# A change to a kernel

A Trainium2 kernel in Tile for eight cores. Each change is traced through the code before it is run; then its result is given, and at the end why.

## The inputs

From the reference program:

~~~python
D_MODEL = 1024
BATCH = 1
SEQ = 1024
DEPTH = 2
HEAD_DIM = 64
ROPE_THETA = 10000.0
EPS = 1e-6
N_MIXERS = 2
DIL_GROUPS = ((128, 1), (512, 4), (2048, 16))
N_DIL_GROUPS = len(DIL_GROUPS)
DIL_HEADS = D_MODEL // HEAD_DIM
DIL_WIDTH = DIL_HEADS * HEAD_DIM
DIL_IN = 3 * N_DIL_GROUPS * DIL_WIDTH + DIL_WIDTH
DIFF_HEADS = D_MODEL // HEAD_DIM // 2
DIFF_QK_DIM = HEAD_DIM
DIFF_V_DIM = 2 * HEAD_DIM
DIFF_WIDTH = DIFF_HEADS * DIFF_V_DIM
DIFF_QK_WIDTH = 2 * DIFF_HEADS * DIFF_QK_DIM
DIFF_IN = 2 * DIFF_QK_WIDTH + 2 * DIFF_WIDTH
Q_BLOCK = 128
N_DIL_LAYERS = (DEPTH + 1) // 2
N_DIFF_LAYERS = DEPTH // 2
kernel_name = "hybrid_dilated_diff_attention_trunk"
_drawn_inputs = setup_float32
def setup_float32(seed: int = 0) -> dict:
    key = jax.random.key(0)
    ks = jax.random.split(key, 12)
    f32 = jnp.float32
    x = jax.random.normal(ks[0], (BATCH, SEQ, D_MODEL), f32)
    norm_pre = 1.0 + 0.05 * jax.random.normal(ks[1], (DEPTH, D_MODEL), f32)
    norm_post = 1.0 + 0.05 * jax.random.normal(ks[2], (DEPTH, D_MODEL), f32)
    dil_w_in = jax.random.normal(ks[3], (N_DIL_LAYERS, D_MODEL, DIL_IN), f32) * D_MODEL ** -0.5
    dil_w_out = jax.random.normal(ks[4], (N_DIL_LAYERS, DIL_WIDTH, D_MODEL), f32) * DIL_WIDTH ** -0.5
    diff_w_in = jax.random.normal(ks[5], (N_DIFF_LAYERS, D_MODEL, DIFF_IN), f32) * D_MODEL ** -0.5
    diff_w_out = jax.random.normal(ks[6], (N_DIFF_LAYERS, DIFF_WIDTH, D_MODEL), f32) * DIFF_WIDTH ** -0.5
    diff_lambda_q1 = 0.1 * jax.random.normal(ks[7], (N_DIFF_LAYERS, DIFF_QK_DIM), f32)
    diff_lambda_k1 = 0.1 * jax.random.normal(ks[8], (N_DIFF_LAYERS, DIFF_QK_DIM), f32)
    diff_lambda_q2 = 0.1 * jax.random.normal(ks[9], (N_DIFF_LAYERS, DIFF_QK_DIM), f32)
    diff_lambda_k2 = 0.1 * jax.random.normal(ks[10], (N_DIFF_LAYERS, DIFF_QK_DIM), f32)
    diff_subln = 1.0 + 0.05 * jax.random.normal(ks[11], (N_DIFF_LAYERS, DIFF_V_DIM), f32)
    return {"x": x, "norm_pre": norm_pre, "norm_post": norm_post,
            "dil_w_in": dil_w_in, "dil_w_out": dil_w_out,
            "diff_w_in": diff_w_in, "diff_w_out": diff_w_out,
            "diff_lambda_q1": diff_lambda_q1, "diff_lambda_k1": diff_lambda_k1,
            "diff_lambda_q2": diff_lambda_q2, "diff_lambda_k2": diff_lambda_k2,
            "diff_subln": diff_subln}
def setup_float32(seed=0):
    import zlib
    import numpy as np
    out = dict(_drawn_inputs(seed))
    spreads = {}
    factors = {'diff_lambda_q2': 23.962,
     'diff_lambda_k2': 46.168,
     'diff_lambda_q1': 8.0,
     'diff_lambda_k1': 8.0}
    for name, (base, spread) in spreads.items():
        noise = np.random.default_rng([zlib.crc32(name.encode()), seed]).standard_normal(out[name].shape)
        drawn = base * np.exp(spread * noise) if base else spread * noise
        out[name] = __import__('jax').numpy.asarray(drawn.astype(out[name].dtype))
    for name, factor in factors.items():
        out[name] = (out[name] * factor).astype(out[name].dtype)
    return out
def setup_inputs():
    return {k: jnp.asarray(v).astype(jnp.bfloat16) for k, v in setup_float32(0).items()}
~~~

## The kernel

This version passes the check below.

~~~python
import heapq
import math
import numpy as np
import ml_dtypes
import concourse.bass as bass
from concourse import mybir
BF = mybir.dt.bfloat16
F32 = mybir.dt.float32
AF = mybir.ActivationFunctionType
ALU = mybir.AluOpType
EPS = 1e-6
GROUPS = [list(range(8))]
LAMBDA_INIT = 0.8 - 0.6 * math.exp(-0.3)
SCALE = 0.125
SQ_MAX = 1.845e19
MS_MAX = 3.4028235e38 / 256.0
def input_shard_spec():
    return {}
def _tables():
    f = 10000.0 ** (-np.arange(0, 64, 2, dtype=np.float32) / 64.0)
    pos = np.arange(1024, dtype=np.float32)
    ang = (f[:, None] * pos[None, :]).astype(np.float32)
    p = np.arange(128)
    cos = np.cos(ang)[p % 32]
    sin = np.sin(ang)[p % 32] * np.where((p % 64) < 32, -1.0, 1.0)[:, None]
    rope = np.stack([cos, sin], 1)
    own = np.zeros((8, 128, 2, 128), np.float32)
    for c in range(8):
        tok = np.concatenate([256 * q + 32 * c + np.arange(32) for q in range(4)])
        own[c] = rope[:, :, tok]
    k = p[:, None]
    q = p[None, :]
    m = np.zeros((128, 4, 128), np.float32)
    m[:, 0] = k <= q
    m[:, 1] = k >= q
    m[:, 2] = (k % 4 == q % 4) & (k // 4 <= q // 4)
    m[:, 3] = k % 4 == q % 4
    ident = np.eye(128, dtype=np.float32)
    swap = np.zeros((128, 128), np.float32)
    swap[p, p ^ 32] = 1.0
    fold = ((k % 32) == (q % 32)).astype(np.float32)
    sel = np.zeros((4, 128), np.float32)
    sel[p // 32, p] = 1.0
    hl = np.zeros((8, 4, 128), np.float32)
    for b in range(4):
        hl[b, b] = hl[4 + b, b] = 1.0
    return rope, own, m, ident, swap, fold, sel, hl
class Net:
    def __init__(self, tc, ins, out):
        self.tc, self.nc, self.ins, self.out = tc, tc.nc, ins, out
        self.now, self.queue, self.seq, self.busy, self.done = 0.0, [], 0, False, set()
    def defer(self, delay, fn, *args):
        self.seq += 1
        heapq.heappush(self.queue, (self.now + delay, self.seq, fn, args))
    def pop(self):
        due, _, fn, args = heapq.heappop(self.queue)
        self.now = max(self.now, due)
        self.busy = True
        fn(*args)
        self.busy = False
    def tick(self, us):
        self.now += us
        if not self.busy:
            while self.queue and self.queue[0][0] <= self.now:
                self.pop()
    def need(self, key):
        assert not self.busy
        while key not in self.done:
            self.pop()
    def flush(self):
        while self.queue:
            self.pop()
    def rstd(self, src_ap, n, tag):
        nc, sm = self.nc, self.small
        v = sm.tile([128, n], F32, tag="rs_v" + tag, bufs=2, name="rs_v")
        self.rstd_ins = nc.vector.tensor_scalar_add(v[:], src_ap, EPS)
        r = sm.tile([128, n], F32, tag="rs_r" + tag, bufs=2, name="rs_r")
        nc.gpsimd.tensor_tensor(r[:], v[:], self.mhalf[:, 0:n], op=ALU.pow)
        return r
    def pt_tile(self, shape, name):
        return self.big.tile(shape, BF, tag="pT", bufs=12, name=name)
    def slot(self, name):
        return self.big.tile([128, 1024], BF, tag="U", bufs=42, name=name)
    def pj(self):
        return self.ps.tile([128, 512], F32, tag="pj", bufs=6, name="pj")
    def pjb(self, shape):
        return self.ps.tile(shape, BF, tag="pj", bufs=6, name="pjb")
    def prologue(self):
        nc, tc, ins = self.nc, self.tc, self.ins
        rope, own, m, ident, swap, fold, sel, hl = _tables()
        b16 = ml_dtypes.bfloat16
        con, big = self.con, self.big
        t = lambda a, n: nc.inline_tensor(np.ascontiguousarray(a), name=n)
        d_rope = t(rope.reshape(128, 2048).astype(b16), "c_rope")
        d_own = t(own.reshape(1024, 256).astype(b16), "c_own")
        d_mask = t(m.reshape(128, 512).astype(b16), "c_mask")
        d_idsw = t(np.concatenate([ident, swap], 1).astype(b16), "c_idsw")
        d_fold = t(fold.astype(np.float32), "c_fold")
        d_sel = t(sel.astype(b16), "c_sel")
        d_hl = t(hl.reshape(8, 512).astype(b16), "c_hl")
        self.x = [None] * 8
        xv = ins["x"][0].rearrange("(t p) d -> p t d", p=128)
        def load_x(tt):
            self.x[tt] = self.slot("x%d" % tt)
            nc.sync.dma_start(self.x[tt][:], xv[:, tt, :])
        load_x(0)
        self.idsw = con.tile([128, 256], BF, name="idsw")
        self.ident, self.swap = self.idsw[:, 0:128], self.idsw[:, 128:256]
        nc.sync.dma_start(self.idsw[:], d_idsw[:])
        load_x(1)
        rows = con.tile([8, 128], BF, name="rows")
        self.hl = con.tile([8, 4, 128], BF, name="hl")
        nc.sync.dma_start(rows[0:8, :], ins["norm_pre"][0].rearrange("(k p) -> k p", p=128))
        pid = nc.sync.partition_id()
        self.w0 = {}
        wv = ins["dil_w_in"][0].rearrange("(k p) c -> p k c", p=128)
        colbase = {"gate": 9216}
        for g in range(3):
            colbase["q%d" % g] = 1024 * g
            colbase["k%d" % g] = 3072 + 1024 * g
            colbase["v%d" % g] = 6144 + 1024 * g
        def load_w0(name):
            w = self.slot("w0" + name)[:].rearrange("p (k c) -> p k c", k=8)
            self.w0[name] = w
            nc.sync.dma_start(w, wv[:, :, bass.ds(pid * 128 + colbase[name], 128)])
        load_x(2)
        load_x(3)
        load_w0("v0")
        nc.sync.dma_start(self.hl[:], d_hl[:].rearrange("k (b e) -> k b e", b=4))
        load_w0("k0")
        self.rope = con.tile([128, 2, 1024], BF, name="rope")
        nc.sync.dma_start(self.rope[:, :, 0:512], d_rope[:].rearrange("p (a t) -> p a t", a=2)[:, :, 0:512])
        load_w0("q0")
        self.mask = con.tile([128, 4, 128], BF, name="mask")
        nc.sync.dma_start(self.mask[:], d_mask[:].rearrange("p (a t) -> p a t", a=4))
        for n in ("v1", "k1", "q1", "v2"):
            load_w0(n)
        load_x(4)
        load_x(5)
        load_w0("k2")
        load_x(6)
        load_w0("q2")
        load_x(7)
        load_w0("gate")
        nc.sync.dma_start(self.rope[:, :, 512:1024], d_rope[:].rearrange("p (a t) -> p a t", a=2)[:, :, 512:1024])
        row1 = con.tile([1, 128], BF, name="row1")
        nc.sync.dma_start(row1[:], ins["diff_subln"][0:1, :])
        self.row1 = row1
        self.own = con.tile([128, 2, 128], BF, name="own")
        nc.sync.dma_start(self.own[:], d_own[bass.ds(pid * 128, 128), :].rearrange("p (a t) -> p a t", a=2))
        self.xr = con.tile([128, 4, 256], BF, name="xr")
        xo = ins["x"][0].rearrange("(q c t) (j e) -> c j t q e", q=4, c=8, t=32, j=4)
        for j in range(4):
            nc.sync.dma_start(self.xr[32 * j:32 * j + 32], xo[bass.ds(pid, 1), j, :, :, :].rearrange("o t q e -> (o t) q e"))
        brow = con.tile([4, 3, 256], BF, name="brow")
        for i, v in enumerate((ins["norm_post"][0], ins["norm_pre"][1], ins["norm_post"][1])):
            nc.sync.dma_start(brow[:, i, :], v.rearrange("(j e) -> j e", j=4))
        sel_t = con.tile([4, 128], BF, name="sel")
        nc.sync.dma_start(sel_t[:], d_sel[:])
        self.fold = con.tile([128, 128], F32, name="fold")
        nc.sync.dma_start(self.fold[:], d_fold[:])
        lrow = con.tile([1, 4, 64], BF, name="lrow")
        for i, n in enumerate(("diff_lambda_q1", "diff_lambda_k1", "diff_lambda_q2", "diff_lambda_k2")):
            nc.sync.dma_start(lrow[:, i, :], ins[n][0:1, :])
        wov = ins["dil_w_out"][0].rearrange("(k p) c -> p k c", p=128)
        self.wo0 = []
        for r in range(8):
            self.wo0.append(self.slot("wo0_%d" % r))
            nc.sync.dma_start(self.wo0[r][:], wov[:, r, :])
        self.ones = con.tile([1, 128], BF, name="ones")
        nc.vector.memset(self.ones[:], 1.0)
        self.mhalf = con.tile([128, 4], F32, name="mhalf")
        nc.gpsimd.memset(self.mhalf[:], -0.5)
        self.one = con.tile([1, 1], F32, name="one")
        nc.vector.memset(self.one[:], 1.0)
        self.ones64 = con.tile([128, 64], BF, name="ones64")
        nc.vector.memset(self.ones64[:], 1.0)
        pt = self.pjb([128, 8])
        nc.tensor.transpose(pt[:], rows[:], self.ident[0:8, 0:8])
        g0 = con.tile([128, 8], BF, name="g0")
        nc.vector.tensor_copy(g0[:], pt[:])
        self.g0 = self.pt_tile([128, 8, 128], "g0x")
        nc.gpsimd.tensor_copy(self.g0[:], g0[:].unsqueeze(2).to_broadcast([128, 8, 128]))
        self.brow, self.sel_t, self.lrow = brow, sel_t, lrow
    def load_l1(self, part):
        nc, ins, big = self.nc, self.ins, self.big
        w1v = ins["diff_w_in"][0].rearrange("(k p) c -> p k c", p=128)
        wo1v = ins["diff_w_out"][0].rearrange("(k p) c -> p k c", p=128)
        for n in part:
            src, base = (wo1v, 0) if n == "o" else (w1v, {"k": 1024, "q": 0, "v": 2048, "g": 3072}[n])
            self.w1[n] = []
            if n in "go":
                half = big.tile([128, 4, 1024], BF, tag="T", bufs=2, name="w1t" + n)
                nc.sync.dma_start(half[:, 0:2, :], src[:, 0:2, base:base + 1024])
                nc.sync.dma_start(half[:, 2:4, :], src[:, 2:4, base:base + 1024])
                self.w1[n] = [half[:, k, :] for k in range(4)]
            for k in range(len(self.w1[n]), 8):
                w = self.slot("w1%s%d" % (n, k))
                nc.sync.dma_start(w[:], src[:, k, base:base + 1024])
                self.w1[n].append(w[:])
    def late_consts(self):
        nc, con = self.nc, self.con
        self.gb = con.tile([128, 3, 256], BF, name="gb")
        for i, w in ((0, 2), (2, 1)):
            p = self.pj()
            nc.tensor.matmul(p[:, 0:256 * w], self.sel_t[:], self.brow[:, i:i + w, :].rearrange("p a e -> p (a e)"), start=True, stop=True)
            nc.scalar.copy(self.gb[:, i:i + w, :].rearrange("p a e -> p (a e)"), p[:, 0:256 * w])
        p = self.pj()
        nc.tensor.matmul(p[:, 0:256], self.ones[:], self.lrow[:].rearrange("p a e -> p (a e)"), start=True, stop=True)
        lv = self.work.tile([128, 4, 64], F32, tag="f2", bufs=2, name="lv")
        nc.vector.tensor_copy(lv[:].rearrange("p a e -> p (a e)"), p[:, 0:256])
        ls = con.tile([128, 2], F32, name="ls")
        lj = self.work.tile([128, 64], F32, tag="ot", bufs=3, name="lj")
        for i in range(2):
            nc.vector.scalar_tensor_tensor(lj[:], lv[:, 2 * i, :], 1.0, lv[:, 2 * i + 1, :], op0=ALU.mult, op1=ALU.mult, accum_out=ls[:, i:i + 1])
        pt = self.pjb([128, 1])
        nc.tensor.transpose(pt[:], self.row1[:], self.ident[0:1, 0:1])
        self.sub = con.tile([128, 1], F32, name="sub")
        nc.vector.tensor_scalar_mul(self.sub[:], pt[:], 0.5 * 0.5 ** 0.5 * (1.0 - LAMBDA_INIT))
        le = con.tile([128, 2], F32, name="le")
        nc.scalar.activation(le[:], ls[:], AF.Exp)
        self.nlam = con.tile([128, 1], F32, name="nlam")
        nc.vector.scalar_tensor_tensor(self.nlam[:], le[:, 1:2], -LAMBDA_INIT, le[:, 0:1], op0=ALU.add, op1=ALU.subtract)
    def norm_x(self, tt):
        nc = self.nc
        h, b = tt // 4, tt % 4
        x = self.x[tt][:]
        junk = self.work.tile([128, 1024], BF, tag="junkx", bufs=1, name="junk")
        ms = self.msx[h][:, b:b + 1]
        nc.scalar.activation(junk[:], x, AF.Square, scale=1.0 / 32.0, accum_out=ms)
    def norm_r(self, h):
        nc, sm = self.nc, self.small
        r = self.rt[h]
        v = sm.tile([128, 4], F32, tag="rxv", bufs=2, name="rxv")
        nc.vector.tensor_scalar_add(v[:], self.msx[h][:], EPS)
        nc.gpsimd.tensor_tensor(r[:, 0:4], v[:], self.mhalf[:, 0:4], op=ALU.pow)
        hl = sm.tile([128, 8], BF, tag="rhl", bufs=2, name="rhl")
        nc.vector.tensor_copy(hl[:, 0:4], r[:, 0:4])
        nc.vector.tensor_tensor(hl[:, 4:8], r[:, 0:4], hl[:, 0:4], op=ALU.subtract)
        def bcast():
            pt = self.pjb([8, 128])
            nc.tensor.transpose(pt[:], hl[:], self.ident)
            rT = sm.tile([8, 128], BF, tag="rT", bufs=2, name="rT")
            nc.vector.tensor_copy(rT[:], pt[:])
            self.tick(0.1)
            self.defer(0.8, spread, rT)
        def spread(rT):
            p = self.pj()
            for b in range(4):
                nc.tensor.matmul(p[:, 128 * b:128 * b + 128], self.hl[:, b, :], rT[:], start=True, stop=True)
            t = self.rope[:, :, 512 * h:512 * h + 512]
            with self.tc.high_priority():
                nc.vector.tensor_tensor(t, t, p[:].unsqueeze(1).to_broadcast([128, 2, 512]), op=ALU.mult)
            self.done.add("spread%d" % h)
            rb = self.rb[h] = self.work.tile([128, 512], F32, tag="rb", bufs=1, name="rb")
            nc.scalar.copy(rb[:], p[:])
            self.tick(0.3)
            self.defer(1.4, perm, rb)
        def perm(rb):
            pp = self.pj()
            for b in range(4):
                nc.tensor.matmul(pp[:, b:b + 1], rb[0:1, :].rearrange("p (i r) -> p r i", r=4)[:, b, :], self.one[:], start=True, stop=True)
            nc.vector.tensor_copy(r[:, 4:8], pp[:, 0:4])
            self.done.add("perm%d" % h)
            self.tick(0.2)
        self.defer(1.9 if h == 0 else 3.0, bcast)
    def fold_g0(self, name, eng):
        w = self.w0[name]
        eng.tensor_tensor(w, w, self.g0[:], op=ALU.mult)
    def norm_xt(self, tt):
        nc = self.nc
        h, b = tt // 4, tt % 4
        pt = self.pjb([128, 8, 128])
        for k in range(8):
            nc.tensor.transpose(pt[:, k, :], self.x[tt][:, 128 * k:128 * k + 128], self.ident)
        dst = self.uT[h][:, :, 128 * b:128 * b + 128]
        if tt in (0, 2, 3, 5, 7):
            nc.vector.tensor_copy(dst, pt[:])
        else:
            nc.scalar.copy(dst, pt[:])
        self.tick(0.53)
    def cols(self, g, ap, b):
        if g == 0:
            return ap[:, 128 * b:128 * b + 128]
        return ap.rearrange("p (i r) -> p r i", r=4)[:, b, :]
    def proj_v(self, h, g, pre=None):
        nc = self.nc
        p = self.pj()
        for b in range(4):
            if pre is not None:
                pre(b)
            for k in range(8):
                nc.tensor.matmul(p[:, 128 * b:128 * b + 128], self.cols(g, self.uT[h][:, k, :], b), self.w0["v%d" % g][:, k, :], start=(k == 0), stop=(k == 7))
            if b < 3:
                self.tick(0.48)
        assert g == 0 or "perm%d" % h in self.done
        r = self.rt[h][:, 0:4] if g == 0 else self.rt[h][:, 4:8]
        nc.vector.tensor_tensor(self.v0[h][g][:], p[:].rearrange("p (b e) -> p b e", b=4), r.unsqueeze(2).to_broadcast([128, 4, 128]), op=ALU.mult)
        self.tick(0.48)
    def rope_apply(self, dst, psum, cos, sin, view, after=None):
        nc = self.nc
        sb = self.work.tile([128, 512], BF, tag="rp_sb", bufs=2, name="rp_sb")
        nc.scalar.copy(sb[:], psum[:])
        t1 = self.work.tile([128, 512], BF, tag="rp_t1", bufs=2, name="rp_t1")
        nc.vector.tensor_tensor(view(t1[:]), view(sb[:]), cos, op=ALU.mult)
        def fin():
            pr = self.pj()
            nc.tensor.matmul(pr[:], self.swap, sb[:], start=True, stop=True)
            t2 = self.work.tile([128, 512], BF, tag="rp_t2", bufs=2, name="rp_t2")
            nc.vector.tensor_tensor(view(t2[:]), view(pr[:]), sin, op=ALU.mult)
            nc.vector.tensor_tensor(dst, t1[:], t2[:], op=ALU.add)
            self.tick(0.22)
            if after is not None:
                after()
        self.defer(1.0, fin)
    def proj_qk(self, h, n, g, after=None):
        nc = self.nc
        p = self.pj()
        for k in range(8):
            nc.tensor.matmul(p[:], self.w0["%s%d" % (n, g)][:, k, :], self.uT[h][:, k, :], start=(k == 0), stop=(k == 7))
            if k % 2 == 1 and k < 7:
                self.tick(0.43)
        assert "spread%d" % h in self.done
        s = slice(512 * h, 512 * h + 512)
        dst = (self.q0 if n == "q" else self.k0)[h][g]
        self.rope_apply(dst, p, self.rope[:, 0, s], self.rope[:, 1, s], lambda a: a, after)
        self.tick(0.43)
    def proj_gate(self, h):
        nc = self.nc
        p = self.pj()
        for k in range(8):
            nc.tensor.matmul(p[:], self.w0["gate"][:, k, :], self.uT[h][:, k, :], start=(k == 0), stop=(k == 7))
            if k % 2 == 1 and k < 7:
                self.tick(0.43)
        t = self.work.tile([128, 512], F32, tag="f2", bufs=2, name="gt0")
        nc.vector.tensor_tensor(t[:], p[:], self.rb[h][:], op=ALU.mult)
        self.sg0[h] = self.silu2(t[:], [128, 512], "sg0")
        self.tick(0.43)
    def silu2(self, p, shape, tag):
        nc = self.nc
        th = self.work.tile([128, 512], BF, tag="th", bufs=2, name="th")
        nc.scalar.activation(th[:], p, AF.Tanh, scale=0.5)
        sg = self.work.tile(shape, BF, tag=tag, bufs=2, name="sg")
        nc.vector.scalar_tensor_tensor(sg[:], th[:], 1.0, p, op0=ALU.add, op1=ALU.mult)
        return sg
    def att0_unit(self, h, g, kind, after=None):
        nc = self.nc
        prev = kind == "prev"
        bs = [b for b in range(4) if not (prev and g == 0 and h == 0 and b == 0)]
        lo = 128 * bs[0]
        sc = [self.pj(), self.pj()]
        def key(b):
            if not prev:
                return h, b
            if g == 0:
                return (h, b - 1) if b else (h - 1, 3)
            return h - 1, b
        for b in bs:
            kh, kb = key(b)
            for hh in range(2):
                r = slice(64 * hh, 64 * hh + 64)
                nc.tensor.matmul(sc[hh][:, 128 * b:128 * b + 128], self.cols(g, self.k0[kh][g][r, :], kb), self.cols(g, self.q0[h][g][r, :], b), start=True, stop=True)
        pT = self.pt_tile([128, 2, 512], "pT")
        for hh in range(2):
            nc.scalar.activation(pT[:, hh, lo:], sc[hh][:, lo:], AF.Exp, scale=SCALE)
        mi = (2 if g == 2 else 0) + (1 if prev else 0)
        for hh in range(2):
            v = pT[:, hh, lo:].rearrange("p (b e) -> p b e", e=128)
            nc.vector.tensor_tensor(v, v, self.mask[:, mi:mi + 1, :].to_broadcast([128, len(bs), 128]), op=ALU.mult)
        first = g == 0 and not prev
        last = g == 2 and (prev or h == 0)
        self.tick(0.55)
        def pv():
            if first:
                self.ov[h] = [self.ps.tile([128, 512], F32, tag="ov", bufs=2, name="ov%d" % i) for i in range(2)]
            num, den = self.ov[h]
            for b in bs:
                kh, kb = key(b)
                for o, lhs in ((num, lambda hh: self.v0[kh][g][:, kb, 64 * hh:64 * hh + 64]), (den, lambda hh: self.ones64[:])):
                    for hh in range(2):
                        nc.tensor.matmul(self.cols(g, o[64 * hh:64 * hh + 64, :], b), lhs(hh), pT[:, hh, 128 * b:128 * b + 128], start=first and b == 0, stop=last and b == 3, tile_position=(0, 64 * hh))
            self.tick(0.55)
            if last:
                self.l0_fin(h)
        self.defer(2.4, pv)
    def l0_att(self, h, g):
        def run():
            self.att0_unit(h, g, "own")
            if g == 0 or h == 1:
                self.defer(1.0, self.att0_unit, h, g, "prev")
        self.defer(1.6, run)
    def l0_fin(self, h):
        with self.tc.high_priority():
            self.l0_fin_(h)
        self.defer(4.7 if h else 14.0, self.mid, h)
    def l0_fin_(self, h):
        nc, tc = self.nc, self.tc
        yt = self.work.tile([128, 512], BF, tag="yt", bufs=1, name="yt")
        den = self.work.tile([128, 512], F32, tag="f2", bufs=2, name="den")
        rc = self.small.tile([128, 16], F32, tag="rc", bufs=2, name="rc")
        rec = self.work.tile([128, 512], F32, tag="f2", bufs=2, name="rec")
        blk = lambda a: a.rearrange("p (c j) -> p c j", j=32)
        num, dn = self.ov[h]
        nc.vector.transpose(den[:], dn[:])
        nc.vector.reciprocal(rc[:], blk(den[:])[:, :, 0])
        nc.vector.transpose(blk(rec[:]), rc[:].unsqueeze(2).to_broadcast([128, 16, 32]))
        nc.vector.scalar_tensor_tensor(yt[:], num[:], 0.5, rec[:], op0=ALU.mult, op1=ALU.mult)
        ys = self.work.tile([128, 8, 64], BF, tag="ys", bufs=1, name="ys")
        tv = lambda a: a.rearrange("w (p s t) -> w p s t", p=2, s=8)
        nc.vector.tensor_tensor(ys[:].rearrange("w s (p t) -> w p s t", p=2), tv(yt[:]), tv(self.sg0[h][:]), op=ALU.mult)
        ya = self.ya[h]
        with tc.collective(replica_groups=GROUPS, shared_outs=[ya[:]], sems=1) as cc:
            inc = cc.remote_dma_broadcast_einops(ya[:], ys[:], remote_sem=cc.sems[0], rearrange="R P S F -> S P R F")
            cc.wait_inc(cc.sems[0], inc, acquire=[ya[:]])
    def mean_sq(self, aps, tag, delay, then, side=None):
        nc, tc = self.nc, self.tc
        n = len(aps)
        ss = self.small.tile([128, n], F32, tag="ss" + tag, bufs=2, name="ss")
        with tc.high_priority():
            for i, a in enumerate(aps):
                junk = self.work.tile([128, 256], BF, tag="junk", bufs=2, name="junkq")
                nc.scalar.activation(junk[:], a, AF.Square, scale=1.0 / 32.0, accum_out=ss[:, i:i + 1])
        def fin():
            with tc.high_priority():
                pf = self.pj()
                nc.tensor.matmul(pf[:, 0:n], self.fold[:], ss[:], start=True, stop=True)
                r = self.rstd(pf[:, 0:n], n, tag)
                if side is not None:
                    with tc.issue_after(self.rstd_ins.ins):
                        side()
                self.tick(0.15)
                then(r)
        self.defer(delay, fin)
    def outproj(self, lhs, wo, po, width):
        nc = self.nc
        for r in range(8):
            for j in range(4):
                nc.tensor.matmul(po[32 * j:32 * j + 32, :], lhs(r), wo[r][:, 256 * j:256 * j + 256], start=(r == 0), stop=(r == 7), tile_position=(0, 32 * j))
    def mid(self, h):
        nc, tc = self.nc, self.tc
        po = self.pj()
        for q in range(2):
            self.outproj(lambda r: self.ya[h][:, r, 32 * q:32 * q + 32], self.wo0, po[:, 256 * q:256 * q + 256], 256)
            self.tick(1.1)
        h1 = self.h1[h]
        g3 = lambda i: self.gb[:, i:i + 1, :].to_broadcast([128, 2, 256])
        u = self.work.tile([128, 2, 256], BF, tag="u1", bufs=1, name="u1")
        pt = {}
        def post(r):
            for q in range(2):
                nc.vector.scalar_tensor_tensor(h1[:, q, :], pg[:, q, :], r[:, q:q + 1], self.xr[:, 2 * h + q, :], op0=ALU.mult, op1=ALU.add)
            hg = self.work.tile([128, 2, 256], F32, tag="f2", bufs=2, name="hg")
            self.mean_sq([h1[:, 0, :], h1[:, 1, :]], "m", 2.6, lambda r: pre(r, hg),
                         side=lambda: nc.vector.tensor_tensor(hg[:], h1[:], g3(1), op=ALU.mult))
            self.done.add("fold2_%d" % h)
        def pre(r, hg):
            nc.vector.tensor_scalar_mul(u[:, 0, :], hg[:, 0, :], r[:, 0:1])
            nc.scalar.mul(u[:, 1, :], hg[:, 1, :], r[:, 1:2])
            self.done.add("fold3_%d" % h)
            self.defer(1.6, trans)
        def trans():
            pt = self.pjb([128, 4, 128])
            for q in range(2):
                for c in range(2):
                    nc.tensor.transpose(pt[:, 2 * q + c, :], u[:, q, 128 * c:128 * c + 128], self.ident)
            with tc.high_priority():
                nc.vector.tensor_copy(self.u1T[h][:], pt[:].rearrange("p (q c) (j t) -> p q c j t", q=2, j=4))
            self.tick(0.3)
            self.done.add("u1T%d" % h)
        pg = self.work.tile([128, 2, 256], F32, tag="f2", bufs=2, name="pg")
        self.mean_sq([po[:, 0:256], po[:, 256:512]], "m", 1.2, post,
                     side=lambda: nc.vector.tensor_tensor(pg[:], po[:].rearrange("p (q e) -> p q e", q=2), g3(0), op=ALU.mult))
    def l1_chunk(self, h, n):
        nc = self.nc
        p = self.pj()
        for m in range(8):
            for k in range(8):
                nc.tensor.matmul(p[:, 64 * m:64 * m + 64], self.w1[n][k][:, 128 * m:128 * m + 128], self.u1T[h][:, :, k % 2, k // 2, :], start=(k == 0), stop=(k == 7))
            if m < 7:
                self.tick(0.27)
        return p
    def l1_proj(self, h, order):
        nc = self.nc
        v3 = lambda a: a.rearrange("p (m t) -> p m t", m=8)
        own = lambda i: self.own[:, i:i + 1, 64 * h:64 * h + 64].to_broadcast([128, 8, 64])
        for n in order:
            p = self.l1_chunk(h, n)
            if n == "g":
                continue
            src = self.work.tile([128, 8, 64], BF, tag="src" + n, bufs=1, name="src" + n)
            flat = src[:].rearrange("p m t -> p (m t)")
            if n == "v":
                nc.scalar.copy(flat, p[:])
                self.l1_send(h, n, src)
            else:
                self.rope_apply(flat, p, own(0), own(1), v3, after=lambda n=n, src=src: self.l1_send(h, n, src))
            self.tick(0.27)
    def l1_send(self, h, n, src):
        tc = self.tc
        dst = {"k": self.kT, "q": self.qT, "v": self.vT}[n][h]
        with tc.collective(replica_groups=GROUPS, shared_outs=[dst[:]], sems=1) as cc:
            inc = cc.remote_dma_broadcast_einops(dst[:], src[:], remote_sem=cc.sems[0], rearrange="R P S (q t) -> S P q R t", sizes={"q": 2})
            cc.wait_inc(cc.sems[0], inc, acquire=[dst[:]])
        self.defer(4.0 if n == "v" else 4.6, self.done.add, n + "T%d" % h)
    def l1_gate(self, h):
        p = self.l1_chunk(h, "g")
        self.sg1[h] = self.silu2(p[:], [128, 512], "sg1")
        self.tick(0.27)
    def tile1(self, ap, b):
        return ap.rearrange("d q r t -> d (q r t)")[:, 128 * b:128 * b + 128]
    def l1_vt(self, h):
        nc = self.nc
        pt = self.pjb([128, 4, 128])
        for b in range(4):
            nc.tensor.transpose(pt[:, b, :], self.tile1(self.vT[h], b), self.ident)
        nc.vector.tensor_copy(self.v1[:, 4 * h:4 * h + 4, 0:128], pt[:])
        self.tick(0.3)
    def l1_scores(self, h, kt):
        nc = self.nc
        b0 = max(0, kt - 4 * h)
        kh, kb = kt // 4, kt % 4
        sc = [self.pj(), self.pj()]
        qv = self.qT[h][:].rearrange("d q r t -> d (q r t)")
        lo = 128 * b0
        for s in range(2):
            r = slice(64 * s, 64 * s + 64)
            nc.tensor.matmul(sc[s][:, lo:], self.tile1(self.kT[kh][r], kb), qv[r, lo:], start=True, stop=True)
        pT = self.pt_tile([128, 2, 512], "p1T")
        lo = 128 * b0
        for s in range(2):
            nc.scalar.activation(pT[:, s, lo:], sc[s][:, lo:], AF.Exp, scale=SCALE)
        if kt >= 4 * h:
            v = pT[:, :, lo:lo + 128]
            nc.vector.tensor_tensor(v, v, self.mask[:, 0:1, :].to_broadcast([128, 2, 128]), op=ALU.mult)
        self.p1[h][kt] = pT
        self.tick(0.3)
    def l1_pv(self, h, b, pTs, pc):
        nc = self.nc
        o = self.ps.tile([128, 2, 256], F32, tag="ov", bufs=2, name="oq")
        n = 4 * h + b + 1
        for s in range(2):
            for kt in range(n):
                nc.tensor.matmul(o[:, s, 0:129], pTs[kt][:, s, 128 * b:128 * b + 128], self.v1[:, kt, 0:129], start=(kt == 0), stop=(kt == n - 1))
        self.tick(0.14 * n)
        sm, wk = self.small, self.work
        with self.tc.high_priority(None if h else 0):
            r = sm.tile([128, 2], F32, tag="r1", bufs=3, name="r1")
            nc.vector.reciprocal(r[:], o[:, :, 128:129].rearrange("p s e -> p (s e)"))
            rl = sm.tile([128, 1], F32, tag="rl", bufs=3, name="rl")
            nc.vector.tensor_tensor(rl[:], r[:, 1:2], self.nlam[:], op=ALU.mult)
            t = wk.tile([128, 128], F32, tag="ot", bufs=3, name="ot")
            nc.scalar.mul(t[:], o[:, 0, 0:128], r[:, 0:1])
            od = wk.tile([128, 128], F32, tag="od", bufs=3, name="od")
            nc.vector.scalar_tensor_tensor(od[:], o[:, 1, 0:128], rl[:], t[:], op0=ALU.mult, op1=ALU.add)
            nc.vector.tensor_scalar(od[:], od[:], SQ_MAX, -SQ_MAX, op0=ALU.min, op1=ALU.max)
            ms = sm.tile([128, 1], F32, tag="oms", bufs=3, name="oms")
            junk = wk.tile([128, 128], BF, tag="junk", bufs=2, name="junko")
            nc.scalar.activation(junk[:], od[:], AF.Square, scale=1.0 / 16.0, accum_out=ms[:])
        self.defer(1.6, self.l1_nrm, h, pc, od, ms)
    def l1_nrm(self, h, pc, od, ms):
        nc, sm, wk = self.nc, self.small, self.work
        with self.tc.high_priority(None if h else 0):
            r0 = sm.tile([128, 1], F32, tag="or0", bufs=3, name="or0")
            v = sm.tile([128, 1], F32, tag="orv", bufs=3, name="orv")
            nc.vector.tensor_scalar_add(v[:], ms[:], 0.5 * EPS)
            nc.gpsimd.tensor_tensor(r0[:], v[:], self.mhalf[:, 0:1], op=ALU.pow)
            lt = sm.tile([128, 1], F32, tag="olt", bufs=3, name="olt")
            nc.vector.tensor_scalar(lt[:], ms[:], MS_MAX, None, op0=ALU.is_lt)
            ob = wk.tile([128, 128], BF, tag="ob", bufs=3, name="ob")
            nc.vector.tensor_scalar(ob[:], od[:], r0[:], lt[:], op0=ALU.mult, op1=ALU.mult)
        self.obs[pc].append(ob)
        if len(self.obs[pc]) == 2:
            self.defer(1.1, self.exchange, h, pc)
    def piece(self, h, b):
        self.l1_pv(h, b, self.p1[h], 2 * h + b // 2)
    def exchange(self, h, pc):
        nc, tc = self.nc, self.tc
        with tc.high_priority(None if h else 0):
            pt = self.pjb([128, 2, 128])
            for i in range(2):
                nc.tensor.transpose(pt[:, i, :], self.obs[pc][i][:], self.ident)
            ysrc = self.work.tile([128, 8, 32], BF, tag="ys1", bufs=2, name="ys1")
            nc.vector.tensor_scalar_mul(ysrc[:].rearrange("p s t -> p (s t)"), pt[:].rearrange("p a e -> p (a e)"), self.sub[:])
            y3 = self.y3[pc]
            with tc.collective(replica_groups=GROUPS, shared_outs=[y3[:]], sems=1) as cc:
                inc = cc.remote_dma_broadcast_einops(y3[:], ysrc[:], remote_sem=cc.sems[0], rearrange="R P S F -> S P R F")
                cc.wait_inc(cc.sems[0], inc, acquire=[y3[:]])
        self.tick(0.15)
        if h == 1:
            self.defer(2.4, self.piece_out, h, pc % 2)
        else:
            self.done.add("y3%d" % pc)
    def piece_out(self, h, q):
        nc, tc = self.nc, self.tc
        pc = 2 * h + q
        yg = self.work.tile([128, 8, 32], BF, tag="yg", bufs=2, name="yg")
        nc.vector.tensor_tensor(yg[:], self.y3[pc][:], self.sg1[h][:].rearrange("p (m t) -> p m t", m=8)[:, :, 32 * q:32 * q + 32], op=ALU.mult)
        po = self.pj()
        self.outproj(lambda r: yg[:, r, :], self.w1["o"], po[:, 0:256], 256)
        self.tick(0.9)
        f = self.work.tile([128, 256], F32, tag="fin", bufs=1, name="fin")
        def fin(r):
            fo = self.work.tile([128, 256], BF, tag="fo", bufs=2, name="fo")
            nc.vector.scalar_tensor_tensor(fo[:], f[:], r[:], self.h1[h][:, q, :], op0=ALU.mult, op1=ALU.add)
            gt = self.big.tile([128, 8, 256], BF, tag="gt", bufs=2, name="gt")[:]
            with tc.collective(replica_groups=GROUPS, shared_outs=[gt], sems=1) as cc:
                inc = cc.remote_dma_broadcast_einops(gt, fo[:], remote_sem=cc.sems[0], repeat="R P F -> S P R F")
                cc.wait_inc(cc.sems[0], inc, acquire=[gt])
            ov = self.out[0].rearrange("(q r t) (j e) -> q j t r e", q=4, r=8, j=4)
            for j in range(4):
                nc.sync.dma_start(ov[pc, j], gt[32 * j:32 * j + 32])
        self.mean_sq([po[:, 0:256]], "p", 0.8, fin, side=lambda: nc.vector.tensor_tensor(f[:], po[:, 0:256], self.gb[:, 2, :], op=ALU.mult))
    def run(self):
        tc, nc = self.tc, self.nc
        with tc.sbuf_pool(name="con", bufs=1) as con, tc.sbuf_pool(name="big", bufs=1) as big, \
                tc.sbuf_pool(name="work", bufs=2) as work, tc.sbuf_pool(name="small", bufs=4) as small, \
                tc.psum_pool(name="ps", bufs=1) as ps:
            self.con, self.big, self.work, self.small, self.ps = con, big, work, small, ps
            self.prologue()
            H = range(2)
            self.uT = [big.tile([128, 8, 512], BF, tag="T", bufs=2, name="uT%d" % h) for h in H]
            self.w1, self.rb = {}, [None, None]
            self.msx = [con.tile([128, 4], F32, name="msx%d" % h) for h in H]
            self.rt = [con.tile([128, 8], F32, name="rt%d" % h) for h in H]
            self.qk0 = [[self.pt_tile([128, 2, 512], "qk%d_%d" % (h, g)) for g in range(3)] for h in H]
            self.k0 = [[t[:, 0, :] for t in r] for r in self.qk0]
            self.q0 = [[t[:, 1, :] for t in r] for r in self.qk0]
            self.v0 = [[con.tile([128, 4, 128], BF, name="v%d_%d" % (h, g)) for g in range(3)] for h in H]
            self.ya = [big.tile([128, 8, 64], BF, name="ya%d" % h) for h in H]
            self.h1 = [big.tile([128, 2, 256], F32, name="h1%d" % h) for h in H]
            self.u1T = [big.tile([128, 2, 2, 4, 32], BF, name="u1T%d" % h) for h in H]
            self.kT = [big.tile([128, 2, 8, 32], BF, name="kT%d" % h) for h in H]
            self.qT = [big.tile([128, 2, 8, 32], BF, name="qT%d" % h) for h in H]
            self.vT = [big.tile([128, 2, 8, 32], BF, name="vT%d" % h) for h in H]
            self.v1 = big.tile([128, 8, 130], BF, name="v1")
            self.y3 = [big.tile([128, 8, 32], BF, name="y3%d" % i) for i in range(4)]
            self.obs = [[] for _ in range(4)]
            self.sg1, self.sg0, self.ov, self.p1 = [None, None], [None, None], [None, None], [{}, {}]
            nc.vector.memset(self.v1[:, :, 128:130], 1.0)
            with tc.manual_schedule(engines={mybir.EngineType.PE, mybir.EngineType.Pool}):
                self.program()
    def program(self):
        nc = self.nc
        for tt in range(4):
            self.norm_x(tt)
            self.norm_xt(tt)
            if tt == 1:
                self.fold_g0("v0", nc.vector)
        self.fold_g0("k0", nc.vector)
        self.fold_g0("q0", nc.vector)
        self.norm_r(0)
        for n in ("v1", "k1", "q1", "v2", "k2", "q2", "gate"):
            self.fold_g0(n, nc.gpsimd if n in ("q1", "k2", "gate") else nc.vector)
        for h in range(2):
            for g in range(3):
                self.proj_v(h, g)
                self.proj_qk(h, "k", g)
                self.proj_qk(h, "q", g, after=lambda h=h, g=g: self.l0_att(h, g))
                if h == 0 and g > 0:
                    for tt in (2 * g + 2, 2 * g + 3):
                        self.norm_x(tt)
                        self.defer(3.0 + (tt % 2), self.norm_xt, tt)
                    if g == 2:
                        self.norm_r(1)
            self.proj_gate(h)
            if h == 0:
                self.late_consts()
                self.load_l1("kqvgo")
        self.need("u1T0")
        self.l1_proj(0, "vkq")
        self.need("fold2_1")
        self.l1_gate(0)
        self.need("fold3_1")
        self.l1_scores(0, 0)
        self.l1_vt(0)
        self.l1_scores(0, 1)
        self.need("u1T1")
        self.l1_proj(1, "q")
        self.l1_scores(0, 2)
        self.l1_proj(1, "k")
        self.l1_scores(0, 3)
        for b in range(4):
            self.piece(0, b)
        self.l1_proj(1, "v")
        for kt in range(8):
            self.defer(0.9 * kt if kt < 5 else 1.8 + 0.55 * kt, self.l1_scores, 1, kt)
        self.defer(3.0, self.l1_vt, 1)
        for b, t in enumerate((5.6, 6.2, 7.0, 7.6)):
            self.defer(t, self.piece, 1, b)
        self.defer(0.5, self.piece_out, 0, 0)
        self.defer(1.6, self.piece_out, 0, 1)
        self.l1_gate(1)
        self.flush()
def kernel(tc, ins, outs):
    Net(tc, ins, outs[0]).run()
~~~

## The check

Each version is built for the chip and then run in the instruction-level simulator with its race detector on. The run must end, and the outputs must be finite and agree with the reference within bounds. A version can fail by a data race, a semaphore race, a deadlock, NaN or inf, wrong values, a read of memory that it has not written, or a refusal by the build. The simulator fills memory that was never written with NaN and refuses most reads of bytes that still belong to an earlier tile. Tile gives a tile its slot at its first write; tiles of one tag take their slots in the order in which the code first writes them, while other ready work may be reordered; a deadlock over slots is found when the kernel is built. The race detector takes semaphore waits and drains, with what follows from them, as order. Queue order serves between TensorE's matmuls and transposes, except in the row-tile case below; on another engine it does not order a compute instruction's write after an earlier compute instruction's read, whatever the distance. It also counts as data races, when nothing orders them, two engines on one PSUM bank and 32-partition quadrant, reads included; two matmuls from different row tiles of one tiling mode into one bank and quadrant; and two Pool instructions in which different Q7 cores both read or both write the same 16 partitions, the cores being counted from each operand's start partition. A wait on an engine's compute instruction covers its earlier compute instructions. Most reads of SBUF or PSUM bytes last written under another tensor's name are refused, padding included.

## Change 1, to the kernel above

~~~diff
--- before.py
+++ after.py
@@ -210,7 +210,7 @@
         lv = self.work.tile([128, 4, 64], F32, tag="f2", bufs=2, name="lv")
         nc.vector.tensor_copy(lv[:].rearrange("p a e -> p (a e)"), p[:, 0:256])
         ls = con.tile([128, 2], F32, name="ls")
-        lj = self.work.tile([128, 64], F32, tag="ot", bufs=3, name="lj")
+        lj = self.work.tile([128, 64], F32, tag="ot", bufs=2, name="lj")
         for i in range(2):
             nc.vector.scalar_tensor_tensor(lj[:], lv[:, 2 * i, :], 1.0, lv[:, 2 * i + 1, :], op0=ALU.mult, op1=ALU.mult, accum_out=ls[:, i:i + 1])
         pt = self.pjb([128, 1])
@@ -548,25 +548,25 @@
             nc.vector.reciprocal(r[:], o[:, :, 128:129].rearrange("p s e -> p (s e)"))
             rl = sm.tile([128, 1], F32, tag="rl", bufs=3, name="rl")
             nc.vector.tensor_tensor(rl[:], r[:, 1:2], self.nlam[:], op=ALU.mult)
-            t = wk.tile([128, 128], F32, tag="ot", bufs=3, name="ot")
+            t = wk.tile([128, 128], F32, tag="ot", bufs=2, name="ot")
             nc.scalar.mul(t[:], o[:, 0, 0:128], r[:, 0:1])
-            od = wk.tile([128, 128], F32, tag="od", bufs=3, name="od")
+            od = wk.tile([128, 128], F32, tag="od", bufs=4, name="od")
             nc.vector.scalar_tensor_tensor(od[:], o[:, 1, 0:128], rl[:], t[:], op0=ALU.mult, op1=ALU.add)
             nc.vector.tensor_scalar(od[:], od[:], SQ_MAX, -SQ_MAX, op0=ALU.min, op1=ALU.max)
-            ms = sm.tile([128, 1], F32, tag="oms", bufs=3, name="oms")
+            ms = sm.tile([128, 1], F32, tag="oms", bufs=4, name="oms")
             junk = wk.tile([128, 128], BF, tag="junk", bufs=2, name="junko")
             nc.scalar.activation(junk[:], od[:], AF.Square, scale=1.0 / 16.0, accum_out=ms[:])
         self.defer(1.6, self.l1_nrm, h, pc, od, ms)
     def l1_nrm(self, h, pc, od, ms):
         nc, sm, wk = self.nc, self.small, self.work
         with self.tc.high_priority(None if h else 0):
-            r0 = sm.tile([128, 1], F32, tag="or0", bufs=3, name="or0")
-            v = sm.tile([128, 1], F32, tag="orv", bufs=3, name="orv")
+            r0 = sm.tile([128, 1], F32, tag="or0", bufs=4, name="or0")
+            v = sm.tile([128, 1], F32, tag="orv", bufs=4, name="orv")
             nc.vector.tensor_scalar_add(v[:], ms[:], 0.5 * EPS)
             nc.gpsimd.tensor_tensor(r0[:], v[:], self.mhalf[:, 0:1], op=ALU.pow)
-            lt = sm.tile([128, 1], F32, tag="olt", bufs=3, name="olt")
+            lt = sm.tile([128, 1], F32, tag="olt", bufs=4, name="olt")
             nc.vector.tensor_scalar(lt[:], ms[:], MS_MAX, None, op0=ALU.is_lt)
-            ob = wk.tile([128, 128], BF, tag="ob", bufs=3, name="ob")
+            ob = wk.tile([128, 128], BF, tag="ob", bufs=4, name="ob")
             nc.vector.tensor_scalar(ob[:], od[:], r0[:], lt[:], op0=ALU.mult, op1=ALU.mult)
         self.obs[pc].append(ob)
         if len(self.obs[pc]) == 2:
@@ -637,7 +637,7 @@
             self.obs = [[] for _ in range(4)]
             self.sg1, self.sg0, self.ov, self.p1 = [None, None], [None, None], [None, None], [{}, {}]
             nc.vector.memset(self.v1[:, :, 128:130], 1.0)
-            with tc.manual_schedule(engines={mybir.EngineType.PE, mybir.EngineType.Pool}):
+            with tc.manual_schedule(engines={mybir.EngineType.PE, mybir.EngineType.Pool, mybir.EngineType.DVE, mybir.EngineType.Activation}):
                 self.program()
     def program(self):
         nc = self.nc
~~~

### Trace

1. The hunks, in order.
- `lj`: tag "ot" from 3 to 2 slots (SBUF, pool work).
- `l1_pv`: `t` joins tag "ot" at 2; "od" goes from 3 to 4; "oms" from 3 to 4.
- `l1_nrm`: "or0", "orv", "olt" and "ob" from 3 to 4.
- `run`: `manual_schedule` gains DVE and Activation beside PE and Pool. No AP, shape, semaphore count or PSUM tag changes.

2. Tag "ot". `lj` is only written by the two `scalar_tensor_tensor` calls in `late_consts` and never read. `t` is written by `nc.scalar.mul(t[:], ...)` and read by the next `od` instruction of the same `l1_pv`. Only one `t` is live at any point of code order, so two slots suffice.

3. What fixed order on DVE and Activation requires. With PE, Pool, DVE and Activation all in code order, every data dependency points backward. A cycle then needs a slot: a first write that stands in code ahead of the last access of the tile holding that slot. Each tag with a deferred reader has to be counted. `defer` and `tick` do not depend on the scheduler, so code order itself is the same as before.

4. Tag "od", h = 0. `piece(0, b)` ticks 0.14·n with n = 1, 2, 3, 4 before writing `od`, then does `self.defer(1.6, self.l1_nrm, ...)`. If piece 0 writes at time 0, pieces 1, 2, 3 write at 0.28, 0.70 and 1.26 when no other callback runs. All are before 1.6, so four `od` tiles and four `ms` tiles can be written before the first `l1_nrm`. With three slots, DVE would reach the fourth `od` write ahead of the first `ob` read. With "od" and "oms" at 4 the four fit.

5. Does h = 1 meet leftovers of h = 0? After piece 3 (time T) `l1_proj(1, "v")` ticks 7 × 0.27 = 1.89, so `l1_nrm` of piece 3, due by T+1.6, runs inside it. The h = 1 pieces are deferred 5.6 to 7.6 past the end of that call, so every h = 0 `od` and `ms` has its last reader earlier in code. Four pieces of h = 1 need four slots at most.

6. Tag "ob". It is written in `l1_nrm` and read by the transposes in `exchange`, 1.1 after the second of a pair. For h = 0 at most four are live, and the last exchange is due by about T+3.0. The first h = 1 `l1_nrm` is past T+7, so it closes at 4. `r0`, `v` and `lt` are consumed inside `l1_nrm`.

7. Rope tags "rp_sb" and "rp_t1", 2 slots. Both are written in `rope_apply`, with `sb` read by the swap matmul and `t1` by the add in `fin`, 1.0 later. Between two `proj_qk` calls the clock moves 0.43 + 3 × 0.43 = 1.72 before the next `rope_apply`, so `fin` has run. In `l1_proj(0, "vkq")` the q chunk ticks 1.89 after the k rope. One pair is live, two at most.

8. Tag "rb", 1 slot: could `spread(1)` come in code before `proj_gate(0)` reads `self.rb[0]`? `norm_r(1)` defers `bcast` by 3.0, and `spread` follows by another 0.8. `proj_gate(0)` starts at once and ticks 3 × 0.43 = 1.29 before its read. The callback due there is the q2 `fin` (0.22), which brings the clock to about 1.5. The read is first, and the Activation copy into `rb` comes after it.

9. Tag "f2", 2 slots. `lv`, `gt0`, `den` and `rec` are consumed in the function that writes them. `pg` and `hg` are declared early but first written in `side()` inside the deferred `fin`, and read by `then(r)` in the same callback. `busy` is true there, so nothing interleaves. "fin" (1 slot) follows the same pattern with `f`.

10. Tags "ssm" and "ssp", 2 slots. Each `mid(h)` has one live `ss`, since its first is read by the fold matmul before `post` makes the second. For `piece_out(0, 0)` and `(0, 1)` inside `l1_gate(1)`: the first writes its `ss` at about 1.47 and its `fin` is due at 2.27; the second starts at about 1.77 and writes at 2.67, before the first `fin`. Two are live, exactly two slots. The h = 1 outputs come later, after exchanges that follow 5.6, so they reuse freed slots, again at most two.

11. Tag "u1", 1 slot: `pre` writes, `trans` reads 1.6 later. `mid(0)` comes 14 after `l0_fin(0)`, while the second half still has about 18 of projection ticks plus attention delays before `l0_fin(1)` and another 4.7. `trans(0)` precedes `pre(1)` in code.

12. Tags "pT" (12) and PSUM. Six qk tiles plus the few `pT` awaiting `pv` stay under 12; later eight `p1T` of h = 1 start after the four h = 0 pieces have read theirs. In "pj" (6), the worst stretch is `l1_gate(1)`: its `p`, two `po` and the two `sc` of `l1_scores` make five, and a `pf` comes when no `sc` is pending. "ov" pairs are consumed by `l0_fin`, or inside `l1_pv`.

13. `issue_after` and `high_priority`: `side()` is issued in code after `tensor_scalar_add` of `rstd`, the same direction as the NoSync edge, so fixed DVE order cannot contradict it. How priority combines with a manual engine is not printed, but PE and Pool already carried both.

14. SBUF space per partition, with 32-byte padding. Big: U 86016, T 16384, pT 24576, gt 8192, others 18464, total 153632. Con: 20960. Work: 35840 with "ot" 1024, "od" 2048, "ob" 1024. Small: 1856. Sum 212288 against about 212,800, so about 500 bytes remain. The growth is 384 bytes ("ot" −512, "od" +512, "ob" +256, small +128). The Trainium skill's SBUF page gives about 208 KiB usable after the 16 KiB descriptor carveout, so it fits, though narrowly.

15. Races: Tile generates the waits from tile access history, whichever order it emits. The fixed order removes none, and no operand changed engine or memory. The collectives stand at the same code points on each core; a DVE wait for `y3` in `piece_out` follows the send of `ysrc` in code on every core, so no cross-core cycle arises.

16. Weighing: the riskiest points are a slot cycle over "od"/"oms" at the four h = 0 pieces, closed by `tag="od", bufs=4` and `tag="oms", bufs=4`, and the two live `ssp` tiles, closed by `bufs=2`. The SBUF sum is the residual risk, then an unseen interaction of the collective with a manual engine. The forecast is a pass.

Verdict before the run: it passes the check (chance of passing: 77 in 100).

### Result

The version passed the check.

## Why change 1 passed

A near version deadlocked:

~~~text
concourse.bass_interp.DeadlockException: Deadlock detected!
Tile od_2046 (needed by I-2047, InstTensorScalarPtr from kernel.py::554) is waiting for a slot of tag 'od' (without tag= or offset=, a tile's tag is its name) of pool 'work' (bufs=3); all of that tag's slots are held by od_1980, od_1997, od_2025.
If the tiles on a line above must be live at the same time, raise bufs= for their tag or give some of them another tag.
Core 0, ins I-2048, InstTensorScalarPtr from kernel.py::555 deadlocked waiting for instruction I-2047, InstTensorScalarPtr from kernel.py::554 to complete in instruction I-2048
[cut]
~~~

From that version to this one (the hunks that bear on the fault; 2 others are left out):

~~~diff
--- before.py
+++ after.py
@@ -549,10 +549,10 @@
             rl = sm.tile([128, 1], F32, tag="rl", bufs=3, name="rl")
             nc.vector.tensor_tensor(rl[:], r[:, 1:2], self.nlam[:], op=ALU.mult)
-            t = wk.tile([128, 128], F32, tag="ot", bufs=3, name="ot")
+            t = wk.tile([128, 128], F32, tag="ot", bufs=2, name="ot")
             nc.scalar.mul(t[:], o[:, 0, 0:128], r[:, 0:1])
-            od = wk.tile([128, 128], F32, tag="od", bufs=3, name="od")
+            od = wk.tile([128, 128], F32, tag="od", bufs=4, name="od")
             nc.vector.scalar_tensor_tensor(od[:], o[:, 1, 0:128], rl[:], t[:], op0=ALU.mult, op1=ALU.add)
             nc.vector.tensor_scalar(od[:], od[:], SQ_MAX, -SQ_MAX, op0=ALU.min, op1=ALU.max)
-            ms = sm.tile([128, 1], F32, tag="oms", bufs=3, name="oms")
+            ms = sm.tile([128, 1], F32, tag="oms", bufs=4, name="oms")
             junk = wk.tile([128, 128], BF, tag="junk", bufs=2, name="junko")
             nc.scalar.activation(junk[:], od[:], AF.Square, scale=1.0 / 16.0, accum_out=ms[:])
~~~

The change puts DVE and Activation in code order as well, so a first write can never run if the last access of the tile whose slot it needs stands behind it in code on the same engine. The message shows the wait: a tile needs a slot of its tag while others hold all of them.

The count of live `od` tiles first reaches four at the h = 0 pieces. `piece(0, b)` runs four times in a row, each moving the clock by `self.tick(0.14 * n)`, that is 0.14, 0.28, 0.42 and 0.56. The last reader of each `od` is in `l1_nrm`, deferred 1.6 behind its write. From the first `od` to the fourth the pieces tick 0.28 + 0.42 + 0.56 = 1.26, and the `fin` of the k rope, due in between, adds 0.22. That makes 1.48, still short of 1.6, so four `od` and four `ms` are written before the first `l1_nrm` runs.

`tag="od", bufs=4` and `tag="oms", bufs=4` give each a slot. The near version had 3: its message shows `od_2046` waiting while `od_1980`, `od_1997` and `od_2025` hold all slots of 'od', and I-2048, the clamp on the same tile, stuck behind I-2047. The reads that would free a slot are the DVE instructions of `l1_nrm`, which stand later in code and so later in a fixed DVE order. Of the lines that differ, those for "od" bear on the message; "oms" has the same count, but no run shows it failing alone.

On a chip. No chip run of this version is shown, and a pass in the simulator leaves that open.

The trace in hindsight. Steps 3 and 4 decided it: the rule for fixed order, and four `od` live before the first `l1_nrm`. The near version's message bears both out.

Step 4's times leave out the 0.22 of the k rope's `fin`, and step 10's leave out the 0.15 of `exchange(0, 1)`, which comes due before `piece_out(0, 0)`; neither changes its count. Step 14 recounts: about 212,800 − 212288 leaves about 500 bytes, and the growth is −512 + 512 + 256 + 128 = 384. Step 12's "under 12" for pT and the five "pj" tiles were estimated, not counted through.

Step 13 left the meeting of priority and manual engines open, and step 16 the space and the collectives; the pass settles that all three build and run in the simulator.

To carry over. When an engine is added to a manual schedule in Tile, count for each tag first written on that engine how many of its tiles, at most, are already first written in code while their last deferred reader on the same engine still stands behind, and give the tag at least that many slots.
